# A change to a kernel

A Trainium2 kernel in raw Bass. Each change is traced through the code before it is run; then its result is given, and at the end why.

## The inputs

From the reference program:

~~~python
D_MODEL = 1024
BATCH = 1
SEQ = 1024
DEPTH = 1
CHUNK = 64
Q_BLOCK = 128
PLE_DIM = 256
D_FF = 4 * D_MODEL
EPS = 1e-6
GLA_HEADS = 4
GLA_DK = D_MODEL // 16
GLA_DV = D_MODEL // 8
GLA_GATE_RANK = 16
GLA_TAU = 16.0
GLA_WIDTH = GLA_HEADS * GLA_DV
MLA_HEADS = 8
MLA_NOPE = 64
MLA_ROPE = 32
MLA_V = 64
MLA_QK = MLA_NOPE + MLA_ROPE
MLA_Q_RANK = 256
MLA_KV_RANK = 128
MLA_WIDTH = MLA_HEADS * MLA_V
ROPE_THETA = 10000.0
D_MIX = GLA_WIDTH + MLA_WIDTH
IN_SPLITS = (GLA_HEADS * GLA_DK, GLA_HEADS * GLA_DK, GLA_WIDTH, GLA_GATE_RANK,
             GLA_WIDTH, MLA_Q_RANK, MLA_KV_RANK, MLA_ROPE)
D_IN = (GLA_HEADS * GLA_DK * 2 + GLA_WIDTH * 2 + GLA_GATE_RANK
        + MLA_Q_RANK + MLA_KV_RANK + MLA_ROPE)
CTX_LEN = 256
GRID_W = 64
N_MIXERS = 3
N_ATTN = (DEPTH + 2) // N_MIXERS
N_FNET = (DEPTH + 1) // N_MIXERS
N_RWKV = DEPTH // N_MIXERS
NORM_EPS = 1e-6
DA_HEADS = 8
DA_HEAD_DIM = D_MODEL // DA_HEADS // 2
ROPE_BASE = 10000.0
SUBLN_EPS = 1e-5
FN_GROUPS = 8
def setup_inputs(seed=0):
    out = dict(first_inputs(seed))
    for name, value in second_inputs(seed + 1).items():
        if name != "x":
            out[name + "_2"] = value
    return out
def setup_inputs(seed=0):
    import zlib
    import numpy as np
    out = dict(_drawn_inputs(seed))
    spreads = {}
    factors = {'gla_gate_b': 3.049,
     'mla_q_norm': 7.237,
     'mla_kv_norm': 3.843,
     'qk_norm_q': 6.832,
     'qk_norm_k': 6.745,
     'ple_norm': 4.795,
     'b_ple_gate': 4.874,
     'ctx_2': 8.0,
     'c_ctx_2': 7.507,
     'norm_gain_2': 8.0,
     'ada_b_2': 8.0,
     'final_gain_2': 7.722,
     'da_lam_q_2': 8.0,
     'da_lam_k_2': 8.0,
     'da_subln_gain_2': 22.15}
    for name, (base, spread) in spreads.items():
        noise = np.random.default_rng([zlib.crc32(name.encode()), seed]).standard_normal(out[name].shape)
        drawn = base * np.exp(spread * noise) if base else spread * noise
        out[name] = jnp.asarray(drawn.astype(out[name].dtype))
    for name, factor in factors.items():
        out[name] = (out[name] * factor).astype(out[name].dtype)
    return out
~~~

## The kernel

This version passes the check below. Parts that the changes do not touch are left out, as marked.

~~~python
from contextlib import ExitStack
import concourse.bass as bass
from concourse import mybir
F32 = mybir.dt.float32
F32R = mybir.dt.float32r
I32 = mybir.dt.int32
ALU = mybir.AluOpType
ACT = mybir.ActivationFunctionType
AX = mybir.AxisListType
P = 128
S = 1024
D = 1024
TT = S // P
KT = D // P
# ... lines 15 to 23 left out
D_FF = 4096
# ... lines 25 to 109 left out
def constants(nc, chip, a):
    c = chip
    c.H = c.sb("residual", [P, TT, D], side="right")
    c.sums = c.sb("sums", [P, TT])
# ... lines 114 to 317 left out
def project_and_prepare(nc, chip, a, d, first):
# ... lines 319 to 347 left out
    with ExitStack() as ctx:
        sb = lambda n, s, dt=F32: c.sb("pp_" + n, s, dt, ctx=ctx)
        sem = lambda n: c.sem("pp_" + n, ctx)
        free = c.H[:].rearrange("p a n -> p (a n)")
# ... lines 352 to 357 left out
        with ExitStack() as early:
            rows = c.sb("pp_rows", [P, 4, D], ctx=early)
            scaled = c.sb("pp_scaled", [P, 2, D], ctx=early)
# ... lines 361 to 409 left out
        roped, turned, hi_ready, lo_ready = sem("roped"), sem("turned"), sem("hi_ready"), sem("lo_ready")
# ... lines 411 to 446 left out
        def _(sp):
# ... lines 448 to 462 left out
            sp.dma_start(gain_row, a["attn_norm"].to_broadcast([P, D])).then_inc(gain_loaded, 16)
# ... lines 464 to 527 left out
        def _(pool):
# ... lines 529 to 554 left out
            def token_rstd(t):
                pool.wait_ge(x_squared, t + 1)
                nc.gpsimd.tensor_scalar(x_mean[:, t:t + 1], c.sums[:, t:t + 1], 1.0 / D, EPS, ALU.mult, ALU.add)\
# ... lines 558 to 596 left out
        def _(act):
# ... lines 598 to 610 left out
            def take(n):
                g, o = outs[n]
                act.wait_ge(result_ready, n + 1)
                if g == 0:
                    nc.scalar.activation(zc[:, o, :], p_bank[n % 2][:, 0:ZW], ACT.Copy).then_inc(copied, 1)
                    act.wait_ge(copied, n + 1)
                    for m, (lo, hi) in enumerate(((GR, GR + MQR), (GR + MQR, GR + MQR + MKVR), (GR + MQR + MKVR, ZW))):
                        if o or m:
                            act.wait_ge(ss_ready, 3 * o + m)
                        nc.scalar.activation(zjunk[:, 0:hi - lo], zc[:, o, lo:hi], ACT.Square,
                                             accum_out=ss[:, o, m:m + 1]).then_inc(ss_ready, 1)
# ... lines 622 to 635 left out
            def squares_q(t):
# ... lines 637 to 639 left out
                for g in range(2):
                    nc.scalar.activation(junk[:, g * QW:(g + 1) * QW], up_bank[g][:, 0:QW], ACT.Square)\
                        .then_inc(squares, 1)
            def squares_k(t):
                act.wait_ge(up_k_ready, t + 1)
                for g in range(2):
                    nc.scalar.activation(
                        junk[:, 768 + g * 256:768 + (g + 1) * 256].rearrange("p (h n) -> p h n", h=4),
                        up_bank[2 + g][:].rearrange("p (h n) -> p h n", h=4)[:, :, 0:MNOPE], ACT.Square)\
# ... lines 649 to 656 left out
            def high(t, m):
                q, g = divmod(m, 2)
                act.wait_ge(turned, 4 * t + m + 1)
# ... lines 660 to 664 left out
            def square_x(t):
# ... lines 666 to 668 left out
                nc.scalar.activation(scaled[:, t % 2], rows[:, t % 4], ACT.Square, accum_out=c.sums[:, t:t + 1])\
# ... lines 670 to 740 left out
        def _(dve):
# ... lines 742 to 837 left out
            def scale_x(t):
                dve.wait_ge(x_rstd_ready, t + 1)
                nc.vector.scalar_tensor_tensor(out=scaled[:, t % 2], in0=rows[:, t % 4], scalar=x_rstd[:, t:t + 1],
# ... lines 841 to 910 left out
        def _(pe):
# ... lines 912 to 968 left out
            def turn(t, m):
# ... lines 970 to 976 left out
                last.then_inc(turned, 1)
            def turn_x(t, b):
# ... lines 979 to 983 left out
                for j in range(4):
                    last = nc.tensor.transpose(x_bank(t, b)[:, tok_of(j)], scaled[:, t % 2, tok_of(4 * b + j)], c.ident[:])
# ... lines 986 to 1009 left out
def gated_linear_attention(nc, chip, a, d, first):
# ... lines 1011 to 1013 left out
    UNITS = [(h, p) for h in range(TT // CH) for p in range(GH // 2)]
# ... lines 1015 to 1017 left out
    BLOCKS = ([(0, 0, P, 0, P)] + [(1, at, 64, 0, 64) for at in range(0, P, 64)] +
              [(NQ - 1, at, 32, 0, 32) for at in range(0, P, 32)] + [(2, at, 16, 16, 16) for at in range(0, P, 32)])
    with ExitStack() as ctx:
# ... lines 1021 to 1029 left out
        v = c.H[:, 0:TT // 2, :].rearrange("p a (b n) -> p (a b) n", n=GH * GDV)
        gate = c.H[:, TT // 2:TT, :].rearrange("p a (b n) -> p (a b) n", n=GH * GDV)
# ... lines 1032 to 1042 left out
        PIECES = 2 * (3 * D // NCOL)
# ... lines 1044 to 1063 left out
        turned, hi_ready, lo_ready = sem("turned"), sem("hi_ready"), sem("lo_ready")
# ... lines 1065 to 1148 left out
        def _(act):
# ... lines 1150 to 1197 left out
            def square(n):
# ... lines 1199 to 1201 left out
                nc.scalar.activation(o_sq[:], banks[3 + n % 2][:, 0:2 * GDV], ACT.Square).then_inc(o_squared, 1)
            def out(u, i):
                h, p = UNITS[u]
                act.wait_ge(turned, 2 * u + i + 1)
# ... lines 1206 to 1230 left out
        def _(dve):
# ... lines 1232 to 1301 left out
            def finish(n):
# ... lines 1303 to 1307 left out
                if i == 0 and u >= 2:
                    dve.wait_ge(turned, 2 * (u - 1))
# ... lines 1310 to 1354 left out
        def _(pe):
# ... lines 1356 to 1363 left out
            def scores(n):
# ... lines 1365 to 1375 left out
                for lv, at, n_s, ahead, n_t in BLOCKS:
                    at_s, at_t = i * P + at, i * P + at + ahead
                    for hd in range(2):
# ... lines 1379 to 1382 left out
                        if (lv, at, n_s, ahead, n_t) == BLOCKS[-1]:
# ... lines 1384 to 1410 left out
            def out(u, hd):
# ... lines 1412 to 1422 left out
                last.then_inc(turned, 1)
# ... lines 1424 to 1456 left out
def latent_attention(nc, chip, a, d):
# ... lines 1458 to 1461 left out
    U = MH * PER
    G = U // 2
# ... lines 1464 to 1486 left out
    with ExitStack() as ctx:
# ... lines 1488 to 1495 left out
        low_score, sums, inv = (sb(x, [P, U, 2]) for x in ("low_score", "sums", "inv"))
# ... lines 1497 to 1504 left out
        inv_ready, prob_ready, turned, hi_ready, lo_ready = (
            sem(x) for x in ("inv_ready", "prob_ready", "turned", "hi_ready", "lo_ready"))
# ... lines 1507 to 1520 left out
        def _(sp):
            for h in range(MH):
# ... lines 1523 to 1531 left out
                if h == 1:
                    sp.dma_start(c.H[:], a["x"][0].rearrange("(t p) n -> p t n", p=P)).then_inc(x_loaded, 16)
            for i in range(2):
                for place, at in ((c.mod_bias[:, i], 0), (mod_scale[:, i], D)):
                    sp.dma_start(place, d["mod_row"][i, at:at + D].rearrange("(k p) -> p k", p=P)).then_inc(mod_loaded, 16)
# ... lines 1537 to 1564 left out
        def _(pe):
# ... lines 1566 to 1592 left out
            def turn(u, i):
# ... lines 1594 to 1602 left out
                last.then_inc(turned, 1)
# ... lines 1604 to 1639 left out
        def _(act):
# ... lines 1641 to 1646 left out
            def exp(u, z):
                _, blocks, first = parts(u)[z]
                act.wait_ge(low_score_ready, 2 * u + z + 1)
                if u >= BUF:
                    act.wait_ge(turned, CHUNKS * (u - BUF + 1))
                nc.scalar.activation(prob[:, u % BUF, first * P:(first + blocks) * P], score_tile(u, z)[:, 0:blocks * P],
                                     ACT.Exp, scale=-1.0, bias=low_score[:, u, z:z + 1],
                                     accum_out=sums[:, u, z:z + 1]).then_inc(exp_ready, 1)
            def high(u, i):
                m = CHUNKS * u + i
                _, blocks, place, b = chunk(u, i)
                act.wait_ge(turned, m + 1)
# ... lines 1659 to 1687 left out
        def _(dve):
# ... lines 1689 to 1693 left out
            def invert(u):
                dve.wait_ge(exp_ready, 2 * u + 2)
                nc.vector.reciprocal(inv[:, u], sums[:, u]).then_inc(inv_ready, 1)
# ... lines 1697 to 1727 left out
class UpPlan:
    BLOCKS, WHOLE = D_FF // (2 * P), 2
# ... lines 1730 to 1737 left out
    READ = (4, 0, 5, 7)
    def __init__(self):
        sizes = [4 if b < self.WHOLE else 7 for b in range(self.BLOCKS)]
        self.first = [sum(sizes[:b]) for b in range(self.BLOCKS + 1)]
        self.operand = [(b, i) for b in range(self.BLOCKS) for i in range(sizes[b])]
        self.operands = self.units = len(self.operand)
        steps = [4 if b < self.WHOLE else 9 for b in range(self.BLOCKS)]
        self.post_first = [sum(steps[:b]) for b in range(self.BLOCKS + 1)]
# ... lines 1746 to 1759 left out
    def last_use(self, i):
        return self.unit(self.BLOCKS - 1, [n for n, x in enumerate(self.RIGHT) if x == ("mixed", i)][0]) + 1
# ... lines 1762 to 1770 left out
def residual_to_differential(nc, chip, a, d):
    c = chip
    G = D_FF // NCOL
# ... lines 1774 to 1812 left out
    BLOCKS, WHOLE, UNITS, OPERANDS = up.BLOCKS, up.WHOLE, up.units, up.operands
    RAW = 2 * FT * HALVES
    RAWS = G * RAW
# ... lines 1816 to 1823 left out
        which, j = divmod(y, FT)
# ... lines 1825 to 1827 left out
    with ExitStack() as ctx:
# ... lines 1829 to 1832 left out
        with ExitStack() as middle:
# ... lines 1834 to 1836 left out
            bias, logit = ple("bias", [P, D]), ple("logit", [P, 2, NCOL])
# ... lines 1838 to 1842 left out
        space_place = sb("space", [P, 1536])
# ... lines 1844 to 1846 left out
        scaled = act_r[:].rearrange("p a n -> p (a n)")
# ... lines 1848 to 1853 left out
        space = space_place[:].rearrange("p (a n) -> p a n", n=NCOL)
# ... lines 1855 to 1859 left out
        pt = scaled.rearrange("p (t n) -> p t n", t=4)
# ... lines 1861 to 1870 left out
        squared, mean_ready, rstd_ready, scaled_ready, turned, x_hi_ready, x_lo_ready = (
            [sem(f"{x}{i}") for i in range(3)] for x in ("squared", "mean_ready", "rstd_ready", "scaled_ready", "turned",
# ... lines 1873 to 1880 left out
        raw_count = lambda q: (MLP_AT // SLOTS if q % 8 < 4 else BLOCKS // 2) + q // 8 + 1
        loads_of = lambda n: n // SLOTS + 1 + (RAWS // 8 if n >= GATE_AT else 0)
# ... lines 1883 to 1924 left out
        rows_at = lambda i, t: scaled if t >= TT else c.H[:, t, :]
        sum_at = lambda t: ctx_sums[:, t - TT:t - TT + 1] if t >= TT else c.sums[:, t:t + 1]
# ... lines 1927 to 1982 left out
        def _(sp):
# ... lines 1984 to 2021 left out
            for b in range(BLOCKS):
                if b + 2 < BLOCKS:
                    for kj in range(2):
                        load_pair(b + 2, kj)
                if b == BLOCKS - 1:
# ... lines 2027 to 2029 left out
            for q in range(8, RAWS):
                load_raw(q)
            for n in range(GATE_AT, GATE_AT + SLOTS):
                sp.wait_ge(up_lo_ready, OPERANDS + RAWS - 8 + n % SLOTS + 1)
# ... lines 2034 to 2037 left out
            sp.dma_start(bias[:], a["b_ple_gate"].to_broadcast([P, D])).then_inc(bias_loaded, 16)
            sp.wait_ge(turned[1], 2 * TT)
# ... lines 2040 to 2044 left out
            def load_context(j):
                sp.wait_ge(turned[2], 2 * (TT + j))
                sp.dma_start(scaled, a["ctx_2"][0, j * P:(j + 1) * P, :]).then_inc(ctx_loaded[j], 16)
# ... lines 2048 to 2107 left out
        def _(pool):
# ... lines 2109 to 2114 left out
                                                       pair_member(hi, b, True).bitcast(F32), ALU.subtract)
                    last.then_inc(w_lo_ready, 1)
                    return
                nc.gpsimd.tensor_tensor(lo, stage[:, n % SLOTS], hi.bitcast(F32), ALU.subtract).then_inc(w_lo_ready, 1)
            def token_rstd(i, t):
                pool.wait_ge(squared[i], t + 1)
                nc.gpsimd.tensor_scalar(mean[:, i, t:t + 1], sum_at(t), 1.0 / D, EPS, ALU.mult, ALU.add)\
                    .then_inc(mean_ready[i], 1)
                pool.wait_ge(mean_ready[i], t + 1)
                nc.gpsimd.tensor_tensor(rstd[:, i, t:t + 1], mean[:, i, t:t + 1], c.minus_half[:, 0:1], ALU.pow)\
                    .then_inc(rstd_ready[i], 1)
            for n in range(MLP_AT):
                split_lo(n)
            def operand_low(m):
                pool.wait_ge(up_hi_ready, m + 1)
                hi, lo = operand_parts(m)
                nc.gpsimd.tensor_tensor(by_k(lo), operand_source(m), by_k(hi).bitcast(F32), ALU.subtract)\
                    .then_inc(up_lo_ready, 1)
            def raw_low(q):
                pool.wait_ge(up_hi_ready, OPERANDS + q + 1)
                nc.gpsimd.tensor_tensor(raw_part(q, 1), raw_tile(q), raw_part(q, 0).bitcast(F32), ALU.subtract)\
                    .then_inc(up_lo_ready, 1)
            for t in range(TT):
                token_rstd(0, t)
                operand_low(t)
            for m in range(TT, OPERANDS):
                operand_low(m)
            for q in range(RAWS):
                raw_low(q)
            for n in range(GATE_AT, PROJ_AT):
                split_lo(n)
            for t in range(TT):
                token_rstd(1, t)
            for n in range(PROJ_AT, DP_AT):
                split_lo(n)
            def shifted_low(t):
                for b in range(2):
                    pool.wait_ge(full_ready, 2 * t + b + 1)
                    hi, lo = ((ctx_hi, ctx_lo) if t >= TT else (c.Xhi.halves[b], c.Xlo.halves[b]))
                    ks = slice(4 * b, 4 * b + 4) if t >= TT else slice(0, 4)
                    tok = tok_of(t - TT if t >= TT else t)
                    nc.gpsimd.tensor_tensor(lo[:, ks, tok], full[b].rearrange("p (k n) -> p k n", n=P),
                                            hi[:, ks, tok].bitcast(F32), ALU.subtract).then_inc(x_lo_ready[2], 1)
            for m in range(KT):
                split_lo(dp_chunk(0, m))
                if 1 <= m < 6:
                    token_rstd(2, m - 1)
                if 2 <= m < 6:
                    shifted_low(m - 2)
            for m in range(KT):
                if m < 3:
                    token_rstd(2, 5 + m)
                if m < 4:
                    shifted_low(4 + m)
                split_lo(dp_chunk(1, m))
            for m in range(KT):
                split_lo(dp_chunk(2, m))
                for at, t in ((0, TT), (5, TT + 1)):
                    if m == at:
                        token_rstd(2, t)
                if m == 3:
                    shifted_low(TT)
            shifted_low(TT + 1)
            for n in range(dp_chunk(3, 0), CHUNKS):
                split_lo(n)
        @block.scalar
        def _(act):
            def split(n):
                act.wait_ge(loaded[n % SLOTS], 16 * loads_of(n))
                hi, _ = parts(n)
                p = (n - DP_AT) // KT
                if p in (0, 1):
                    act.wait_ge(gate_ready, TT * (p + 1))
                elif p >= 2:
                    act.wait_ge(result_ready, done_at[p - 2])
                if p >= 0 and sorted_columns(p):
                    for b in range(2):
                        last = nc.scalar.activation(pair_member(hi, b, True), pair_member(stage[:, n % SLOTS], b, False),
                                                    ACT.Copy)
                    last.then_inc(w_hi_ready, 1)
# ... lines 2195 to 2203 stand in the diff
                    if j == 0:
                        act.wait_ge(turned[i], 2 * t + b + 1)
                    if i < 2:
                        nc.scalar.activation(c.Xhi[:, k, tok_of(t)], turn_bank[i][b][:, tok_of(j)], ACT.Copy,
                                             scale=c.gains[:, 1 + i, k:k + 1]).then_inc(x_hi_ready[i], 1)
                    else:
                        z = t // TT
                        nc.scalar.activation(turned_place(i, t, 0, k), turn_bank[i][b][:, tok_of(j)], ACT.Identity,
                                             scale=c.mod_gain[:, z, k:k + 1], bias=c.mod_bias[:, z, k:k + 1])\
                            .then_inc(x_hi_ready[i], 1)
            def operand_high(m):
                b, i = up.operand[m]
                if m >= KT:
                    act.wait_ge(unit_done, up.dead_after(m - KT))
                if b < WHOLE:
                    act.wait_ge(up_loaded[up.slot(b, i % 2)], 16 * (b // 2 + 1))
                else:
                    kind, x = up.LEFT[i]
                    if kind == "raw":
                        act.wait_ge(up_loaded[up.slot(b, x[0])], 16 * (b // 2 + 1))
                    else:
                        act.wait_ge(sum_ready, 4 * (b - WHOLE) + x + 1)
                nc.scalar.activation(by_k(operand_parts(m)[0]), operand_source(m), ACT.Copy).then_inc(up_hi_ready, 1)
            def mixed_high(k, i):
                act.wait_ge(mixed_ready, 4 * k + (0, 2, 1, 3).index(i) + 1)
                nc.scalar.activation(mixed(i, 0, k), term[i], ACT.Copy).then_inc(mixed_hi_ready, 1)
            def copy_first(b):
                act.wait_ge(unit_done, up.unit(b, 0) + 1)
                if b > WHOLE:
                    act.wait_ge(post_done, up.post(b - 1, 0) + 1)
                nc.scalar.activation(first_product, unit_bank(b, 0)[:], ACT.Copy).then_inc(first_copied, 1)
            def rectify(b, i, bank):
                act.wait_ge(unit_done, up.unit(b, i if b < WHOLE else 4) + 1)
                _, _, _, slot = up.stores(b)[i]
                n = up.stored_before(b, i)
                if n:
                    act.wait_ge(inner_stored[slot], 16 * n)
                nc.scalar.activation(squares[slot], bank[:], ACT.Relu).then_inc(rectified, 1)
            def raw_high(q):
                g, which, j, half = raw_of(q)
                act.wait_ge(raw_loaded[q % 8], 16 * raw_count(q))
                if q % RAW == 0 and g >= 2:
                    act.wait_ge(down_ready, DOWN * (g - 1))
                elif j == 0 and g == 0:
                    act.wait_ge(unit_done, up.last_use((1, 0, 2, 3)[q // FT]))
                elif q == RAW:
                    act.wait_ge(post_done, up.posts)
                    for slot in (2, 3):
                        act.wait_ge(inner_stored[slot], 16 * up.stored_upto(BLOCKS - 1, slot))
                nc.scalar.activation(raw_part(q, 0), raw_tile(q), ACT.Copy).then_inc(up_hi_ready, 1)
            for n in range(MLP_AT):
                split(n)
            act.wait_ge(out_ready, TT)
            for t in range(TT):
                act.wait_ge(out_added, TT + t + 1)
                square(0, t)
                if t:
                    x_high(0, t - 1)
                operand_high(t)
            x_high(0, TT - 1)
            act.wait_ge(out_ready, 2 * TT)
            for k in range(4):
                for i in (0, 2, 1, 3):
                    mixed_high(k, i)
                for i in up.PLAIN_AT[k]:
                    rectify(*divmod(i, 4), unit_bank(*divmod(i, 4)))
            for m in range(TT, up.first[WHOLE] + 4):
                operand_high(m)
            for i in up.PLAIN_AT[4]:
                rectify(*divmod(i, 4), unit_bank(*divmod(i, 4)))
            for m in range(up.first[WHOLE] + 4, up.first[WHOLE + 1]):
                operand_high(m)
            for b in range(WHOLE, BLOCKS):
                ahead = range(up.first[b + 1], up.first[b + 2]) if b + 1 < BLOCKS else ()
                for m in ahead[0:1]:
                    operand_high(m)
# ... lines 2280 to 2289 stand in the diff
                split(gate_chunk(0, k))
            for t in range(TT):
                act.wait_ge(down_added, (G - 1) * DOWN + HALVES * (t + 1))
                square(1, t)
                if t:
                    x_high(1, t - 1)
            act.wait_ge(down_ready, DOWNS)
            for k in range(PK):
                split(proj_chunk(0, k))
            x_high(1, TT - 1)
            def pt_high(h):
                for k in range(PK):
                    act.wait_ge(pt_turned, PK * h + k + 1)
                    nc.scalar.activation(pT_hi[:, k, cols_of(h)], pt_bank[k][:], ACT.Copy).then_inc(pt_hi_ready, 1)
            def modulated_square(t):
                act.wait_ge(ple_added, TT + t + 1)
                square(2, t)
            def context_square(j):
                act.wait_ge(ctx_loaded[j], 16)
                nc.scalar.activation(ctx_lo[:, :, tok_of(j)], scaled.rearrange("p (k n) -> p k n", n=P), ACT.Square,
                                     accum_out=sum_at(TT + j)).then_inc(squared[2], 1)
            def copy(n):
                r = rope_index[n]
                act.wait_ge(result_ready, n + 1)
                if r >= 2:
                    act.wait_ge(lo_ready, lows_upto[ropes[r - 2]])
                elif r == 0:
                    act.wait_ge(x_lo_ready[2], 2 * TILES)
                nc.scalar.activation(x[:, r % 2], dp_bank[n % NBANK][:], ACT.Copy).then_inc(copied, 1)
            def high(n):
                kind = outs[n][1]
                if n in rope_index:
                    act.wait_ge(roped, rope_index[n] + 1)
                else:
                    act.wait_ge(result_ready, n + 1)
                stored_before(act, n)
                nc.scalar.activation(out_hi[:, n % 2, 0:width(n)] if kind == "z" else
                                     out_hi[:, n % 2, 0:width(n)].bitcast(F32R), source(n),
                                     ACT.Silu if kind == "z" else ACT.Copy, scale=Q_SCALE if kind == "q" else 1.0)\
                    .then_inc(hi_ready, 1)
            def sigmoid(n):
                act.wait_ge(logit_ready, n + 1)
                nc.scalar.activation(logit[:, n % 2], logit[:, n % 2], ACT.Sigmoid).then_inc(sig_ready, 1)
            pt_high(0)
            split(gate_chunk(1, 0))
            split(gate_chunk(1, 1))
            pt_high(1)
            for n in range(TT):
                sigmoid(n)
                if n + 2 < KT:
                    split(gate_chunk(1, n + 2))
                if n == TT - 1:
                    act.wait_ge(proj_ready, TT)
                    for k in range(PK):
                        split(proj_chunk(1, k))
            for t in range(TT):
                sigmoid(TT + t)
                split(dp_chunk(0, t))
                if 1 <= t < 6:
                    modulated_square(t - 1)
                if 2 <= t < 6:
                    x_high(2, t - 2)
            modulated_square(5)
            x_high(2, 4)
            for n in range(N):
                p, kind, f, at = outs[n]
                o = n - first_of[p]
                if p + 1 < DPG and o < KT:
                    split(dp_chunk(p + 1, o))
                if kind in ("q", "k"):
                    copy(n)
                if n - 1 in rope_index:
                    high(n - 1)
                if n not in rope_index:
                    high(n)
                if n < 2:
                    modulated_square(6 + n)
                if n < 3:
                    x_high(2, 5 + n)
                for j in range(CT):
                    if n == KT + 5 * j:
                        context_square(j)
                    if n == KT + 3 + 4 * j:
                        x_high(2, TT + j)
        @block.vector
        def _(dve):
            def scale(i, t):
                dve.wait_ge(rstd_ready[i], t + 1)
                nc.vector.tensor_scalar(scaled, rows_at(i, t), rstd[:, i, t:t + 1], None, ALU.mult)\
                    .then_inc(scaled_ready[i], 1)
            def x_low(i, t, b):
                dve.wait_ge(x_hi_ready[i], KT * t + 4 * (b + 1))
                for j in range(4):
                    k = 4 * b + j
                    nc.vector.scalar_tensor_tensor(out=c.Xlo[:, k, tok_of(t)], in0=turn_bank[i][b][:, tok_of(j)],
                                                   scalar=c.gains[:, 1 + i, k:k + 1],
                                                   in1=c.Xhi[:, k, tok_of(t)].bitcast(F32), op0=ALU.mult,
                                                   op1=ALU.subtract).then_inc(x_lo_ready[i], 1)
            def norm_tile(i, t):
                if t:
                    x_low(i, t - 1, 0)
                scale(i, t)
                if t:
                    x_low(i, t - 1, 1)
            for n in range(HALVES * TT):
                half, t = divmod(n, TT)
                dve.wait_ge(out_ready, n + 1)
                nc.vector.tensor_tensor(c.H[:, t, cols_of(half)], c.H[:, t, cols_of(half)], out_bank[n % 3][:], ALU.add)\
                    .then_inc(out_added, 1)
                if half:
                    norm_tile(0, t)
            for b in range(2):
                x_low(0, TT - 1, b)
            def whole(k, kj, h, place):
                nc.vector.tensor_tensor(place, c.Xhi[:, 4 * kj + k, cols_of(h)].bitcast(F32),
                                        c.Xlo[:, 4 * kj + k, cols_of(h)].bitcast(F32), ALU.add).then_inc(whole_ready, 1)
            def mixed_terms(k):
                t1, t2, t3, t4 = term
                if k == 0:
                    dve.wait_ge(x_lo_ready[0], KT * TT)
                else:
                    dve.wait_ge(mixed_hi_ready, 4 * k)
                    dve.wait_ge(mixed_lo_ready, 4 * k)
                whole(k, 0, 0, t1)
                whole(k, 0, 1, t3)
                whole(k, 1, 1, t2)
                whole(k, 1, 0, t4)
                dve.wait_ge(whole_ready, 4 * k + 4)
                nc.vector.tensor_tensor(t1, t3, t1, ALU.subtract).then_inc(mixed_ready, 1)
                nc.vector.tensor_tensor(t3, t2, t3, ALU.subtract).then_inc(mixed_ready, 1)
                dve.wait_ge(mixed_ready, 4 * k + 2)
                nc.vector.tensor_tensor(t2, t2, t1, ALU.subtract).then_inc(mixed_ready, 1)
                dve.wait_ge(mixed_ready, 4 * k + 3)
                nc.vector.tensor_tensor(t4, t4, t2, ALU.subtract).then_inc(mixed_ready, 1)
                for n, i in enumerate((0, 2, 1, 3)):
                    dve.wait_ge(mixed_hi_ready, 4 * k + n + 1)
                    nc.vector.tensor_tensor(mixed(i, 1, k), term[i], mixed(i, 0, k).bitcast(F32), ALU.subtract)\
                        .then_inc(mixed_lo_ready, 1)
            def left_sum(b, i):
                n = 4 * (b - WHOLE)
                if b == WHOLE and i == 0:
                    dve.wait_ge(mixed_hi_ready, 16)
                    dve.wait_ge(mixed_lo_ready, 16)
                elif b > WHOLE:
                    dve.wait_ge(up_lo_ready, up.first[b - 1] + (3, 3, 4, 6)[i])
                if i == 0:
                    for kj in range(2):
                        dve.wait_ge(up_loaded[up.slot(b, kj)], 16 * (b // 2 + 1))
                elif i in (1, 3):
                    dve.wait_ge(sum_ready, n + (i + 1) // 2)
                x, y, op = ((quadrant(b, 0, 1), quadrant(b, 1, 1), ALU.add), (by_k(term[0]), quadrant(b, 0, 0), ALU.subtract),
                            (quadrant(b, 0, 0), quadrant(b, 0, 1), ALU.subtract),
                            (quadrant(b, 1, 0), by_k(term[1]), ALU.subtract))[i]
                nc.vector.tensor_tensor(by_k(term[i]), x, y, op).then_inc(sum_ready, 1)
            def square_rectified(b, i):
                dve.wait_ge(rectified, 4 * b + i + 1 if b < WHOLE else 4 * WHOLE + b - WHOLE + 1)
                slot = up.stores(b)[i][3]
                nc.vector.tensor_tensor(squares[slot], squares[slot], squares[slot], ALU.mult).then_inc(post_done, 1)
            def square_of(b, i, value):
                slot = up.stores(b)[i][3]
                n = up.stored_before(b, i)
                if n:
                    dve.wait_ge(inner_stored[slot], 16 * n)
                nc.vector.scalar_tensor_tensor(out=squares[slot], in0=value, scalar=0.0, in1=value, op0=ALU.max,
                                               op1=ALU.mult).then_inc(post_done, 1)
            def sums_up(b):
                bank = [unit_bank(b, i)[:] for i in range(4)]
                u2 = first_sum[b % 2]
                dve.wait_ge(unit_done, up.unit(b, 1) + 1)
                dve.wait_ge(first_copied, b - WHOLE + 1)
                nc.vector.tensor_tensor(u2, bank[1], first_product, ALU.add).then_inc(post_done, 1)
# ... lines 2461 to 2487 left out
            for b in range(WHOLE, BLOCKS):
                more = b + 1 < BLOCKS
# ... lines 2490 to 2500 left out
            for n, (g, t, half) in enumerate(downs):
                dve.wait_ge(down_ready, n + 1)
                nc.vector.tensor_tensor(c.H[:, t, cols_of(half)], c.H[:, t, cols_of(half)], down_bank[n % 5][:],
# ... lines 2504 to 2523 left out
            def gated(n):
# ... lines 2525 to 2530 left out
                nc.vector.tensor_tensor(c.H[:, t, cols_of(half)], c.H[:, t, cols_of(half)], logit[:, n % 2], ALU.add)\
# ... lines 2532 to 2591 left out
        def _(pe):
            def turn(i, t):
                pe.wait_ge(scaled_ready[i], t + 1)
                for b in range(2):
# ... lines 2596 to 2599 left out
                    for j in range(4):
                        last = nc.tensor.transpose(turn_bank[i][b][:, tok_of(j)], scaled[:, tok_of(4 * b + j)], c.ident[:])
                    last.then_inc(turned[i], 1)
# ... lines 2603 to 2656 left out
            for b in range(WHOLE, BLOCKS):
# ... lines 2658 to 2660 left out
            for n, (g, t, half) in enumerate(downs):
# ... lines 2662 to 2667 left out
                else:
                    pe.wait_ge(post_done, up.bank_read(BLOCKS - 2, 3) if n == 0 else up.bank_read(BLOCKS - 1, n - 1))
# ... lines 2670 to 2755 left out
class HeadNorm:
    ZS, RING, HALF = 4, 3, TT // HALVES
    def __init__(self, chip, d, ctx, weights, subln_gain):
# ... lines 2759 to 2761 left out
        with ExitStack() as placed:
            sb = lambda name, shape, dt=F32: c.sb("hn_" + name, shape, dt, placed)
            sb("x_place", [P, 16384])
            hi0, self.gate, last = sb("w_hi0", [P, KT, NCOL], F32R), sb("gate", [P, D]), sb("w_lo1_last", [P, NCOL], F32R)
# ... lines 2766 to 2789 left out
        self.squared, self.sq_hi_ready = sem("squared"), sem("sq_hi_ready")
# ... lines 2791 to 2834 left out
    def square(self, act, n):
# ... lines 2836 to 2841 left out
        self.nc.scalar.activation(self.sq[:, n % 2], self.o[:, h], ACT.Square).then_inc(self.squared, 1)
    def square_high(self, act, n):
        act.wait_ge(self.squared, n + 1)
# ... lines 2845 to 2895 left out
    def mix(self, dve, n):
        dve.wait_ge(self.squared, n + 1)
# ... lines 2898 to 2901 left out
def differential_attention(nc, chip, a, d, hn):
# ... lines 2903 to 2915 left out
    with ExitStack() as ctx:
# ... lines 2917 to 2922 left out
        sums = c.da_sums
# ... lines 2924 to 2934 left out
        turned, hi_ready, lo_ready = sem("turned"), sem("hi_ready"), sem("lo_ready")
# ... lines 2936 to 2979 left out
        def _(pe):
# ... lines 2981 to 2995 left out
            def turn(n, i):
# ... lines 2997 to 3007 left out
                last.then_inc(turned, 1)
# ... lines 3009 to 3045 left out
        def _(act):
# ... lines 3047 to 3050 left out
            def exp(n, z):
                act.wait_ge(low_score_ready, 2 * n + z + 1)
                if n >= BUF:
                    act.wait_ge(turned, CHUNKS * (n - BUF + 1))
                nc.scalar.activation(prob[:, n % BUF, z], scores[z][:, 0:K], ACT.Exp, scale=-1.0,
                                     bias=low_score[:, n, z:z + 1], accum_out=sums[:, n, z:z + 1])\
                    .then_inc(exp_ready, 1)
            def high(n, i):
                j, e = 4 * i, min(4 * i + 4, KB)
                act.wait_ge(turned, CHUNKS * n + i + 1)
# ... lines 3061 to 3103 left out
        def _(dve):
# ... lines 3105 to 3119 left out
            def weigh(n):
                dve.wait_ge(exp_ready, 2 * n + 2)
                nc.vector.reciprocal(inv[:, n:n + 1], sums[:, n, 1:2]).then_inc(inv_ready, 1)
                dve.wait_ge(inv_ready, n + 1)
                nc.vector.tensor_scalar(ratio[:, n:n + 1], inv[:, n:n + 1], sums[:, n, 0:1], lam[:], ALU.mult, ALU.mult)\
# ... lines 3125 to 3167 left out
def head_norm_project(nc, chip, a, d, out, hn):
# ... lines 3169 to 3175 left out
    with ExitStack() as ctx:
# ... lines 3177 to 3187 left out
        def _(sp):
# ... lines 3189 to 3192 left out
            sp.dma_start(gate[:], d["mod_row"][0:1, 2 * D:3 * D].to_broadcast([P, D])).then_inc(gate_loaded, 16)
# ... lines 3194 to 3201 left out
            sp.dma_start(final_gain, a["final_gain_2"].rearrange("(a n) -> a n", a=1).to_broadcast([P, D]))\
                .then_inc(final_gain_loaded, 16)
            for t in range(TT):
                sp.wait_ge(out_ready, t + 1)
                sp.dma_start(out[0, t * P:(t + 1) * P, :], c.H[:, t, :]).then_inc(c.out_stored, 16)
            sp.wait_ge(c.out_stored, 16 * TT)
        @block.gpsimd
        def _(pool):
            def token_rstd(t):
                pool.wait_ge(norm_summed, t + 1)
                nc.gpsimd.tensor_scalar(mean[:, t:t + 1], c.sums[:, t:t + 1], 1.0 / D, EPS, ALU.mult, ALU.add)\
# ... lines 3213 to 3223 left out
        def _(act):
# ... lines 3225 to 3242 left out
            for t in range(TT):
# ... lines 3244 to 3246 left out
                nc.scalar.activation(square_place, c.H[:, t, :], ACT.Square, accum_out=c.sums[:, t:t + 1])\
# ... lines 3248 to 3293 left out
        def _(dve):
# ... lines 3295 to 3305 left out
            def add(n):
# ... lines 3307 to 3312 left out
                nc.vector.tensor_tensor(c.H[:, t, cols], c.H[:, t, cols], bank, ALU.add).then_inc(added, 1)
            def final(t):
                dve.wait_ge(rstd_ready, t + 1)
                nc.vector.scalar_tensor_tensor(out=c.H[:, t, :], in0=c.H[:, t, :], scalar=rstd[:, t:t + 1],
# ... lines 3317 to 3357 left out
def program(nc, a, out):
    with ExitStack() as ctx:
# ... lines 3360 to 3363 left out
        d = {
# ... lines 3365 to 3372 left out
            "mod_row": scratch("mod_row", [2, 3 * D]),
# ... lines 3374 to 3415 left out
def kernel(**inputs):
# ... lines 3417 to 3426 left out
    out = nc.dram_tensor("out", (1, S, D), F32, kind="ExternalOutput").ap()
# ... lines 3428 to 3430 left out
~~~

## The check

Each version is built for the chip and then run in the instruction-level simulator with its race detector on. The run must end, and the outputs must be finite and agree with the reference within bounds. A version can fail by a data race, a semaphore race, a deadlock, NaN or inf, wrong values, a read of memory that it has not written, or a refusal by the build. The simulator fills memory that was never written with NaN and refuses most reads of bytes that still belong to an earlier tile.

## Change 1, to the kernel above

~~~diff
--- before.py
+++ after.py
@@ -2195,9 +2195,7 @@
                     return
                 nc.scalar.activation(hi, stage[:, n % SLOTS], ACT.Copy).then_inc(w_hi_ready, 1)
             def square(i, t):
-                if t:
-                    act.wait_ge(turned[i], 2 * t)
-                nc.scalar.activation(scaled, c.H[:, t, :], ACT.Square, accum_out=c.sums[:, t:t + 1]).then_inc(squared[i], 1)
+                nc.scalar.activation(space_place[:, 0:D], c.H[:, t, :], ACT.Square, accum_out=c.sums[:, t:t + 1]).then_inc(squared[i], 1)
             def x_high(i, t):
                 for k in range(KT):
                     b, j = divmod(k, 4)
@@ -2280,10 +2278,13 @@
                 copy_first(b)
                 for m in ahead[1:5]:
                     operand_high(m)
+                if b == BLOCKS - 1:
+                    for q in range(8):
+                        raw_high(q)
                 rectify(b, 1, unit_bank(b, 0))
                 for m in ahead[5:]:
                     operand_high(m)
-            for q in range(RAWS):
+            for q in range(8, RAWS):
                 raw_high(q)
             act.wait_ge(down_ready, DOWN * (G - 1))
             for k in range(KT):
~~~

### Trace

1. Hunks in order.
 - Hunk one, `square(i, t)`: drops `if t: act.wait_ge(turned[i], 2 * t)` and moves the elementwise output from `scaled` to `space_place[:, 0:D]`. The accumulator `c.sums[:, t:t + 1]` and `squared[i]` stay.
 - Hunk two, ACT's block loop: at `b == BLOCKS - 1`, `raw_high(0..7)` now runs before `rectify(b, 1, unit_bank(b, 0))`. The later loop becomes `range(8, RAWS)`. Touched: `raw_part`, `raw_loaded`, `unit_done`, `up_hi_ready`.

2. Is the new operand legal? `space_place` is [P, 1536] and D = 1024, so columns 0 to 1023 fit, in SBUF and F32. ACT may write SBUF, and no allocation grows. The squares themselves are junk: only the accumulator is read, by `token_rstd` through `sum_at(t)`. This closes.

3. Who else holds `space_place`? It is viewed as `space`, three pieces of NCOL columns. The lines that hand those pieces out are left out, so whether a live piece lies under columns 0 to 1023 cannot be settled here.

4. What did the removed wait order? First, ACT's own junk write to `scaled` after PE's transposes; that need is gone with the write. Second, everything downstream of `squared[i]`. Old chain for t = 1, i = 0: `turned[0] >= 2`, square, `squared[0] = 2`, Pool's `token_rstd` reaching `rstd_ready[0] = 2`, then DVE `scale(0, 1)`, which writes `scaled`. PE's `turn(0, 0)` reads `scaled` in two halves, each ending in `last.then_inc(turned[i], 1)`. So `turned[0] = 2` meant that both halves of tile 0 had been read before `scale(0, 1)` overwrote them.

5. Does something else still order `scale(i, t)` behind `turn(i, t - 1)`? Its own wait is `dve.wait_ge(rstd_ready[i], t + 1)`. Pool's chain to that value waits on `squared[i]` and `mean_ready[i]`, neither of which PE raises. In `norm_tile(0, 1)` DVE first runs `x_low(0, 0, 0)`, waiting `x_hi_ready[0] >= KT*0 + 4 = 4`. ACT raises that after four copies of k = 0..3, all b = 0, behind `turned[0] >= 2*0 + 0 + 1 = 1`. That proves only the first half read. The copies needing `turned[0] >= 2` are k = 4..7, reaching `x_hi_ready[0] = 8`; DVE waits for 8 only in `x_low(0, 0, 1)`, placed after `scale(0, 1)`.

6. The second half reads `scaled[:, tok_of(4 * b + j)]` with b = 1, columns 512 to 1023, and `scale(0, 1)` writes all of `scaled`. Middle trip t = 4: `x_low(0, 3, 0)` gives `x_hi_ready >= 28`, so `turned >= 7`, while 8 is needed. Last trip t = 7: 52, so `turned >= 13`, while 14 is needed. Each trip is one half short.

7. Could the add in front of `norm_tile` supply it? That add waits `out_ready` (i = 0) or `down_ready` (i = 1), raised by PE. The Trainium skill's TensorE page says matmuls start and complete in program order, so it would help only if PE issues `turn(i, t - 1)` before the product of tile t. PE's interleaving is left out. `turn(i, t - 1)` itself waits for `scaled_ready[i] >= t`, which follows the add, the square and the rstd of tile t - 1; turning before tile t's product would stall PE on that chain. No printed line gives that order. The Trainium skill's overview also says engines run in parallel and synchronize only through semaphores.

8. Third norm, i = 2: `modulated_square(t)` waits only `ple_added >= TT + t + 1`. Pool runs `token_rstd(2, t)` before `shifted_low(t - 1)`, so `rstd_ready[2] = t + 1` also lacks proof of the last turn. DVE's placing of `scale(2, t)` is left out. `load_context` keeps its own `turned[2]` wait.

9. Does hunk two hang or miscount? At the last block `ahead` is empty, so all operand highs are issued and the raws still follow them: `up_hi_ready` reaches OPERANDS + q + 1 in the same order, which Pool's `raw_low` expects. The `unit_done` waits at j = 0 name units of the last block. `rectify` there needs unit 4 and an earlier `inner_stored` count and is merely delayed; a cycle would need a PE unit or an SP load to depend on that rectify, and PE's unit waits are left out. The down-phase waits on `bank_read(BLOCKS - 2, 3)` and then `bank_read(BLOCKS - 1, n - 1)` concern products after the units. No printed cycle appears.

10. Weighing: hunk two shows no fault, and the use of `space_place` stays open. The removed wait was the printed guard for `scaled` between PE's second-half transposes and DVE's next `scale`, and the remaining waits stop at `2*t - 1`. Timing may often hide the overlap, but an unordered read and write is what the race detector reports. Forecast: a data race on `scaled`, first in the first norm around tile 1; only an unseen PE order could cover it.

Verdict before the run: it fails with a data race (chance of passing: 9 in 100).

### Result

The version failed with a data race.

~~~text
RaceCondition: Single-core race (core 0)
WRITE(rm_act_r) without proper synchronization with prior op READ(rm_act_r) which is PE instruction #3231, but this WRITE is only synchronized with PE instructions through #3230.
Prior Instruction I-13330 :  PE Matmult out=[dt.float32@rm_down4_set:[[512, 128], [1, 128]]] in=[dt.float32@ident_set:[[128, 128], [1, 128]], dt.float32@rm_act_r_set+512:[[1024, 128], [1, 128]]] start_tensor_calc=True stop_tensor_calc=True is_transpose=True tile_size=(128, 128) tile_position=(0, 0) 
Current Instruction I-11320 : DVE TensorScalarPtr wait:S[rm_rstd_ready0]>=2 out=[dt.float32@rm_act_r_set:[[1024, 128], [1, 1024]]] in=[dt.float32@residual_set+1024:[[8192, 128], [1, 1024]], dt.float32@rm_rstd_set+1:[[30, 128], [1, 1]]] op0=AluOpType.mult reverse0=False op1=AluOpType.bypass reverse1=False apply_transpose=False is_tensor_scalar_addr=False is_scalar_tensor_tensor=False is_tensor_tensor_scan=False negate_second_output=False  update:S[rm_scaled_ready0]++1
~~~

## Trying a fix

Steps 4 to 6 found this: the Current DVE write, waiting `rm_rstd_ready0` >= 2, is `scale(0, 1)`; the Prior PE read at `rm_act_r_set+512` belongs to `turn(0, 0)`'s second half. The lost wait belongs before `scale`; `square` also needs its own junk-write order, kept by `squared[i]`.

~~~diff
--- before.py
+++ after.py
@@ -2196,4 +2196,6 @@
                 nc.scalar.activation(hi, stage[:, n % SLOTS], ACT.Copy).then_inc(w_hi_ready, 1)
             def square(i, t):
+                if t:
+                    act.wait_ge(squared[i], t)
                 nc.scalar.activation(space_place[:, 0:D], c.H[:, t, :], ACT.Square, accum_out=c.sums[:, t:t + 1]).then_inc(squared[i], 1)
             def x_high(i, t):
@@ -2377,4 +2379,6 @@
             def scale(i, t):
                 dve.wait_ge(rstd_ready[i], t + 1)
+                if t:
+                    dve.wait_ge(turned[i], 2 * t)
                 nc.vector.tensor_scalar(scaled, rows_at(i, t), rstd[:, i, t:t + 1], None, ALU.mult)\
                     .then_inc(scaled_ready[i], 1)
~~~

`turned[i] >= 2 * t` counts both halves of each earlier tile, in all three norms, and the old chain already held `scale` behind that count, so no new cycle arises. The `squared[i]` wait names only earlier ACT squares. The remaining risks are a live piece of `space_place` under columns 0 to 1023, and early raw operands overwriting or stalling something in left-out lines. Chance of passing: 72 in 100.

The patched version passed the check.

The run confirms the wait before `scale` as a cure; the patched version was not run on a chip. Both parts of the change stay, and `square` may still run during PE's second-half transposes. "`square` also needs its own junk-write order" is false for i = 0: `out_added >= TT + t + 1` follows `scale(0, t - 1)`, whose chain already implies `squared[0] >= t`. For i = 1 and 2 the need rests on left-out lines; no run tested that wait alone.

## Why change 1 failed

A writer must be ordered behind the last reader of the bytes it overwrites. The rule comes from the message, and the Trainium skill's overview agrees, calling unsynced concurrent access to one memory a real hazard between parallel engines. Before the change the protection stood at a distance: `act.wait_ge(turned[i], 2 * t)` in `square` reached the DVE write through `squared[i]` and `rstd_ready[i]`. A chip could be harmed whenever PE's second half runs late, since the transposes would take in the next tile's rows; how often was not run.

The trace in hindsight. The forecast was right, by the real cause. Steps 4 to 6 decided it: the count 1 against the needed 2, and for later trips 7 against 8 and 13 against 14, all hold on recount. Step 4's list is short by one item: the removed wait also kept each square's junk write behind the square before it, since `turned[i] >= 2 * t` comes after `squared[i] >= t`. In the first norm the wait on `out_added` still gives that order; for the other two the lines that would show it are left out, and the patched version's `act.wait_ge(squared[i], t)` supplies it.

Step 7 rested on left-out PE lines, with a guess that early turning "would stall PE"; the message settles it, since the write was covered only up to the transpose before the one it raced with. Steps 3 and 9 also leaned on unseen lines; the patched version keeps `space_place[:, 0:D]` and the moved `raw_high` calls, so the check accepts both. Step 8's suspicion for i = 2 was not shown by the failing run, which reported the first norm; the wait inside `scale` covers whichever of those writes go through it.

To carry over. When a wait is removed because its own instruction no longer touches the buffer, follow the semaphore that instruction raises and check whether any later access, on the same engine or another, got its ordering through it. Count the remaining waits against the last read, since here they stopped one half short.
